# A change to a kernel

A Trainium2 kernel in raw Bass. Each change is traced through the code before it is run; then its result is given, and at the end why.

## The inputs

From the reference program:

~~~python
D_MODEL = 2048
BATCH = 1
SEQ = 512
DEPTH = 1
DEC_BATCH = 8
DEC_SEQ = 8
PAST_LEN = 4096
PAGE_SIZE = 128
H_RET = 4
DK_RET = 128
DV_RET = 256
H_GLA = 4
DK_GLA = 128
DV_GLA = 256
GLA_RANK = 16
GLA_TEMP = 16.0
D_MIX = H_RET * DV_RET + H_GLA * DV_GLA
CHUNK = 64
ROPE_BASE = 10000.0
PEER_HEADS = 8
PEER_NKEYS = 128
PEER_DQ = 256
PEER_TOPK = 16
PEER_BLOCK = 128
N_EXPERTS = PEER_NKEYS * PEER_NKEYS
EPS = 1e-6
IN_SPLITS = (H_RET * DK_RET, H_RET * DK_RET, H_RET * DV_RET, H_RET * DV_RET,
             H_GLA * DK_GLA, H_GLA * DK_GLA, H_GLA * DV_GLA, H_GLA * DV_GLA, GLA_RANK)
D_IN = sum(IN_SPLITS)
IN_CUTS = tuple(int(c) for c in np.cumsum(IN_SPLITS)[:-1])
kernel_name = "hymba_retnet_gla_peer_step"
_drawn_inputs = setup_inputs
def setup_inputs(seed: int = 0) -> dict:
    key = jax.random.key(seed)
    ks = jax.random.split(key, 20)
    n = jax.random.normal
    f32 = jnp.float32
    return {
        "x_prompt": n(ks[0], (BATCH, SEQ, D_MODEL), f32),
        "x_sample": n(ks[1], (DEC_BATCH, DEC_SEQ, D_MODEL), f32),
        "state_ret": 0.5 * n(ks[2], (DEPTH, DEC_BATCH, H_RET, DK_RET, DV_RET), f32),
        "state_gla": 0.5 * n(ks[3], (DEPTH, DEC_BATCH, H_GLA, DK_GLA, DV_GLA), f32),
        "w_norm_mix": 1.0 + 0.01 * n(ks[4], (DEPTH, D_MODEL), f32),
        "w_in": n(ks[5], (DEPTH, D_MODEL, D_IN), f32) * D_MODEL ** -0.5,
        "w_gla_a2": n(ks[6], (DEPTH, GLA_RANK, H_GLA * DK_GLA), f32) * GLA_RANK ** -0.5,
        "b_gla_a": 0.1 * n(ks[7], (DEPTH, H_GLA * DK_GLA), f32),
        "gn_ret_w": 1.0 + 0.01 * n(ks[8], (DEPTH, H_RET, DV_RET), f32),
        "gn_ret_b": 0.01 * n(ks[9], (DEPTH, H_RET, DV_RET), f32),
        "gn_gla_w": 1.0 + 0.01 * n(ks[10], (DEPTH, H_GLA, DV_GLA), f32),
        "w_out": n(ks[11], (DEPTH, D_MIX, D_MODEL), f32) * D_MIX ** -0.5,
        "w_norm_ffn": 1.0 + 0.01 * n(ks[12], (DEPTH, D_MODEL), f32),
        "w_pq": n(ks[13], (DEPTH, D_MODEL, PEER_HEADS * PEER_DQ), f32) * D_MODEL ** -0.5,
        "sub_keys1": n(ks[14], (DEPTH, PEER_HEADS, PEER_NKEYS, PEER_DQ // 2), f32) * (PEER_DQ // 2) ** -0.5,
        "sub_keys2": n(ks[15], (DEPTH, PEER_HEADS, PEER_NKEYS, PEER_DQ // 2), f32) * (PEER_DQ // 2) ** -0.5,
        "u_tab": n(ks[16], (DEPTH, N_EXPERTS, D_MODEL), f32) * D_MODEL ** -0.5,
        "v_tab": 0.5 * n(ks[17], (DEPTH, N_EXPERTS, D_MODEL), f32),
        "w_norm_final": 1.0 + 0.01 * n(ks[18], (D_MODEL,), f32),
    }
def setup_inputs(seed=0):
    import zlib
    import numpy as np
    out = dict(_drawn_inputs(seed))
    spreads = {}
    factors = {'gn_ret_w': 131.441,
     'gn_ret_b': 123.162,
     'gn_gla_w': 130.406,
     'w_norm_final': 182.834,
     'w_norm_ffn': 34.981}
    for name, (base, spread) in spreads.items():
        noise = np.random.default_rng([zlib.crc32(name.encode()), seed]).standard_normal(out[name].shape)
        drawn = base * np.exp(spread * noise) if base else spread * noise
        out[name] = __import__('jax').numpy.asarray(drawn.astype(out[name].dtype))
    for name, factor in factors.items():
        out[name] = (out[name] * factor).astype(out[name].dtype)
    return out
~~~

## The kernel

This version passes the check below. Parts that the changes do not touch are left out, as marked.

~~~python
# ... lines 1 to 3 stand in the diff
from concourse import mybir
F32 = mybir.dt.float32
F32R = mybir.dt.float32r
U32 = mybir.dt.uint32
ALU = mybir.AluOpType
ACT = mybir.ActivationFunctionType
AX = mybir.AxisListType
P = 128
D = 2048
KT = D // P
SEQ, NSEQ, LSEQ = 512, 8, 8
NSMP = NSEQ * LSEQ
TILES = SEQ // P + 1
PTILES = TILES - 1
TP = TILES * P
PAST = 4096
EPS = 1e-6
H, DK, DV = 4, 128, 256
RANK, TEMP = 16, 16.0
PROJ = 2 * (2 * H * DK + 2 * H * DV)
NB = 512
KQ = 4
QR, KR, VR, GR, QG, KG, VG, GG = 0, 512, 1024, 2048, 3072, 3584, 4096, 5120
SUB, BLK = 8, 32
LOG_A_MIN = -20.0
EXP_MAX = 80.0
HEADS, NKEYS, TOPK, DQ = 8, 128, 16, 128
HK = HEADS * TOPK
# ... lines 32 to 39 left out
NGATHER = HK + HK // 2
# ... lines 41 to 50 left out
class Steps:
    def __init__(self, eng, sem):
        self.eng, self.sem, self.base, self.n, self.offset = eng, sem, 0, 0, 0
# ... lines 54 to 62 left out
def bcast(ap, axis, count):
    shape = list(ap.shape)
    shape.insert(axis, count)
    return ap.unsqueeze(axis).broadcast_to(shape)
class Alloc:
    def __init__(self, nc, ctx, name):
        self.nc, self.ctx, self.name, self.sems = nc, ctx, name, []
        ctx.callback(self.clear)
    def clear(self):
        for sem in self.sems:
            self.nc.gpsimd.sem_clear(sem)
        self.nc.all_engine_barrier()
    def sb(self, name, shape, dt=F32):
        return self.ctx.enter_context(self.nc.sbuf_tensor(f"{self.name}_{name}", shape, dt))
    def ps(self, name, shape):
        return self.ctx.enter_context(self.nc.psum_tensor(f"{self.name}_{name}", shape, F32))
    def sem(self, name):
        self.sems.append(self.ctx.enter_context(self.nc.semaphore(f"{self.name}_{name}")))
        return self.sems[-1]
    def gpsimd_dma_sem(self, name):
        return self.nc.alloc_semaphore(f"{self.name}_{name}")
def newton_rsqrt(nc, dve, out, mean, root, tmp):
# ... lines 85 to 90 left out
    dve(nc.vector.tensor_scalar(tmp, tmp, -0.5, 1.5, ALU.mult, ALU.add))
    dve.wait()
# ... lines 93 to 99 stand in the diff
        a = Alloc(nc, ctx, name)
        if dense is None:
# ... lines 102 to 118 stand in the diff
        if w_col_dram is not None:
            w_col = a.sb("w_col", [P, KT])
            ss, mean, root, rstd, tmp = (a.sb(s, [P, TILES]) for s in ("ss", "mean", "root", "rstd", "tmp"))
            w_col_in, squared, meaned, rooted, normed, dstep = (
                a.sem(s) for s in ("w_col_in", "squared", "meaned", "rooted", "normed", "dstep"))
        if late:
            junk, halved = a.sb("junk", [P, D]), a.sem("halved")
        if row is not None:
            row_stored = a.gpsimd_dma_sem("row_stored")
        if small is not None:
            sraw = X[1][:]
            shi, slo = (w[0][:].rearrange("p k n -> p (k n)") for w in (whi, wlo))
            half = [turn[0][:].rearrange("p a b -> p (a b)"), turn[1][:, 0, :]]
            spread = [turn[2][0:RANK, t, :] for t in range(PTILES)] + [turn[1][0:RANK, 1, 0:NSMP]]
            sstage, slow = junk[0:RANK, 0:SEQ + NSMP], junk[0:RANK, D // 2:D // 2 + NSMP]
# ... lines 134 to 137 left out
        if residual is not None:
            rstep, squared = a.sem("rstep"), a.sem("squared")
# ... lines 140 to 162 left out
        def _(sp):
            def load_x(t):
                wait(sp, turned, 4 * (t - 1))
                if late:
                    wait(sp, squared, t - 1)
                if row is not None and t > 1 and t % 2 == 0:
                    sp.wait_ge(row_stored, 16)
                R = tile_rows(t)
                sp.dma_start(X[t % 2][0:R, :], src[t * P:t * P + R, :]).then_inc(x_in[t % 2], 16)
# ... lines 172 to 179 stand in the diff
            load(0, 3)
            for t in range(2, TILES):
                load_x(t)
            if small is not None:
                sp.wait_ge(turned, 4 * PTILES)
                sp.wait_ge(squared, PTILES)
                sp.dma_start(sraw, small[0].rearrange("p k n -> p (k n)")).then_inc(small_in, 16)
# ... lines 187 to 192 stand in the diff
                pool.wait_ge(normed, 1)
                pool.dma_start(row[0], X[0][:]).then_inc(row_stored, 16)
                pool.wait_ge(normed, TILES)
                for x in range(2):
                    pool.dma_start(row[1, x * NSMP:(x + 1) * NSMP, :], X[PTILES % 2][0:NSMP, :]).then_inc(row_stored, 16)
                pool.wait_ge(row_stored, 48)
        @block.scalar
        def _(act):
            def root_of_mean(t):
                R, at = tile_rows(t), slice(t, t + 1)
                nc.scalar.activation(junk[0:R, :], X[t % 2][0:R, :], ACT.Square, accum_out=ss[0:R, at]).then_inc(squared, 1)
                act.wait_ge(meaned, t + 1)
                nc.scalar.activation(root[0:R, at], mean[0:R, at], ACT.Sqrt).then_inc(rooted, 1)
            def split_rows_hi(t, b):
                g, R = 4 * t + b, tile_rows(t)
                act.wait_ge(turned, g + 1)
# ... lines 209 to 218 left out
            def split_hi(blk, q):
                act.wait_ge(raw_in[q], 16 * (blk + 1))
                if q < KQ - 1:
                    wait(act, unit_done, (KQ - 1) * (blk - 1) + q + 1)
                else:
                    wait(act, bank_done, TILES * blk)
                nc.scalar.copy(whi[q][:], raw[q][:]).then_inc(hi_done, 1)
            def load_residual(blk, t):
                R = tile_rows(t)
                act.dma_start(resid[t][0:R, :], residual[t * P:t * P + R, bass.ds(blk * NB, NB)]).then_inc(resid_in[t], 16)
            def evacuate(blk, t):
# ... lines 230 to 243 left out
                act.dma_start(dst[t * P:(t + 1) * P, bass.ds(blk * NB, NB)], stage[t][:]).then_inc(stored[t], 16)
                if residual is not None:
                    nc.scalar.activation(resid[t][:], stage[t][:], ACT.Square,
                                         accum_out=squares[:, blk, t:t + 1]).then_inc(squared, 1)
                    act.wait_ge(squared, TILES * blk + t + 1)
                    if blk < blocks - 1:
                        load_residual(blk + 1, t)
            if ident_dram is not None:
                act.dma_start(ident[:], ident_dram).then_inc(ident_in, 16)
            if w_col_dram is not None:
                act.dma_start(w_col[:], w_col_dram).then_inc(w_col_in, 16)
# ... lines 255 to 267 stand in the diff
                root_of_mean(0)
            for t in range(1, TILES):
                for b in range(4):
                    split_rows_hi(t, b)
                if late:
                    act.wait_ge(x_in[t % 2], 16 * (t // 2 + 1))
# ... lines 274 to 276 left out
            evacuate(0, PTILES)
            def block(blk):
                for q in range(1, KQ):
# ... lines 280 to 285 left out
            if small is not None:
                act.wait_ge(small_in, 16)
                act.wait_ge(unit_done, (KQ - 1) * (blocks - 1) + 1)
                nc.scalar.copy(shi, sraw).then_inc(small_hi, 1)
                act.wait_ge(small_done, 1)
                nc.scalar.copy(sstage[:, 0:SEQ], half[0][0:RANK, :]).then_inc(small_copied, 1)
                nc.scalar.copy(slow, half[1][0:RANK, NSMP:P]).then_inc(small_copied, 1)
                act.wait_ge(small_copied, 2)
                act.wait_ge(small_scaled, 2)
                act.dma_start(small[1], sstage).then_inc(small_stored, 16)
# ... lines 296 to 301 left out
        def _(vec):
            dve = Steps(vec, dstep) if w_col_dram is not None else None
            def norm_late(t):
                R, at = tile_rows(t), slice(t, t + 1)
                vec.wait_ge(squared, t + 1)
                nc.vector.tensor_scalar(mean[0:R, at], ss[0:R, at], 1.0 / D, EPS, ALU.mult, ALU.add).then_inc(meaned, 1)
# ... lines 308 to 311 left out
            def norm_all():
                dve(nc.vector.tensor_reduce(ss[:], squares[:].rearrange("p b t -> p t b"), AX.X, ALU.add))
                dve.wait()
                nc.vector.tensor_scalar(mean[:], ss[:], 1.0 / D, EPS, ALU.mult, ALU.add).then_inc(meaned, 1)
# ... lines 316 to 318 left out
            def scale(t):
                R, at = tile_rows(t), slice(t, t + 1)
                vec.wait_ge(x_in[t % 2], 16 * (t // 2 + 1))
                nc.vector.tensor_scalar(X[t % 2][0:R, :], X[t % 2][0:R, :], rstd[0:R, at], None, ALU.mult).then_inc(normed, 1)
# ... lines 323 to 335 left out
            def split_lo(blk, q):
                vec.wait_ge(hi_done, KQ * blk + q + 1)
                nc.vector.tensor_tensor(wlo[q][:], raw[q][:], whi[q][:].bitcast(F32), ALU.subtract).then_inc(lo_done, 1)
# ... lines 339 to 397 left out
            if small is not None:
# ... lines 399 to 406 left out
                nc.vector.tensor_tensor(sstage[:, SEQ:SEQ + NSMP], half[1][0:RANK, 0:NSMP], slow, ALU.add).then_inc(small_summed, 1)
# ... lines 408 to 414 left out
        def _(pe):
            def turn_rows(t, b):
                g, R = 4 * t + b, tile_rows(t)
                if b == 0:
                    if scaled:
                        pe.wait_ge(normed, t + 1)
                    else:
                        pe.wait_ge(x_in[t % 2], 16 * (t // 2 + 1))
# ... lines 423 to 426 left out
                ins.then_inc(turned, 1)
            def products(blk, q, t):
                if q == 0:
                    wait(pe, staged, TILES * (blk - 1) + t + 1)
                for k in range(ks):
                    kk = q * ks + k
                    first, end = kk == 0, kk == KT - 1
# ... lines 434 to 443 left out
            def steady(blk):
                for q in range(KQ):
                    if small is not None and isinstance(blk, int) and q == KQ - 1:
                        small_products()
                    pe.wait_ge(lo_done, KQ * blk + q + 1)
# ... lines 449 to 464 left out
            if ident_dram is not None:
# ... lines 466 to 468 left out
            for t in range(TILES):
                for q in range(KQ):
# ... lines 471 to 475 left out
            middle(pe, steady)
            steady(blocks - 1)
# ... lines 478 to 484 stand in the diff
        a = Alloc(nc, ctx, name)
        qk_r = a.sb("qk_r", [P, 8, DK])
        v_r = a.sb("v_r", [P, H, DV])
        g_r = a.sb("g_r", [P, H * DV])
        qk_g = a.sb("qk_g", [P, 8, DK])
        v_g = a.sb("v_g", [P, H, DV])
# ... lines 491 to 513 stand in the diff
        rb = a.sb("rb", [P, 8, DK // 2])
        kd, kd_s = a.sb("kd", [P, H, DK]), a.sb("kd_s", [NSMP, H, DK])
        qT = a.sb("qT", [P, H, P])
# ... lines 517 to 537 left out
        klr, klr_s = a.sb("klr", [P, H, DK]), a.sb("klr_s", [NSMP, H, DK])
        qc_s = a.sb("qc_s", [P, H, NSMP])
        sdec, sdec_s = a.sb("sdec", [P, H]), a.sb("sdec_s", [P, H, NSEQ])
        S8 = [a.sb(f"S8_{s}", [P, NSEQ, DV]) for s in range(2)]
        qm = a.sb("qm", [P, NSEQ * (NSMP + LSEQ)])
        km = a.sb("km", [NSMP, NSEQ, DK])
        tr = [a.ps(f"tr{b}", [P, 4, P]) for b in range(2)]
        sc = a.ps("sc", [P, 4 * P])
        op = [a.ps(f"o{b}", [P, 2, DV]) for b in range(2)]
        st = [a.ps(f"st{b}", [P, 2, DV]) for b in range(2)]
# ... lines 548 to 555 stand in the diff
        (z_made, z_log, la_made, args_made, decays_made, g_turned, g_weighted, g_scored, g_masked, g_out, g_read, kl_turned,
         kl_copied, g_squared, g_silu, g_mixed) = (a.sem(s) for s in (
             "z_made", "z_log", "la_made", "args_made", "decays_made", "g_turned", "g_weighted", "g_scored", "g_masked",
             "g_out", "g_read", "kl_turned", "kl_copied", "g_squared", "g_silu", "g_mixed"))
        st_made, st_used, var_made, root_made, s_silu, s_mixed = (
            a.sem(s) for s in ("st_made", "st_used", "var_made", "root_made", "s_silu", "s_mixed"))
        o_made, o_copied, q_masked, k_masked = (a.sem(s) for s in ("o_made", "o_copied", "q_masked", "k_masked"))
        r_mix_stored, g_mix_stored, s_mix_stored = (
            a.gpsimd_dma_sem(f"{n}_mix_stored") for n in ("r", "g", "s"))
        s8_in = [a.gpsimd_dma_sem(f"s8_in{s}") for s in range(2)]
        s8_out = [a.gpsimd_dma_sem(f"s8_out{s}") for s in range(2)]
        final_out, dstep, astep = a.sem("final_out"), a.sem("dstep"), a.sem("astep")
        block = ctx.enter_context(nc.Block())
        def rows(t):
            return NSMP if t == SMP else P
        def front(t):
            return 0 if t == SMP else t + 1
        def heads_at(t):
            return (None, None) if t == PTILES - 1 else (2 * front(t), 2 * front(t) + 1)
        st_order, sums_order = [], []
        for t in [SMP] + list(range(PTILES)):
# ... lines 577 to 589 left out
        def seg(t, kind):
            R = rows(t)
            G = R // BLK
            size = {"D": H * G * 4 * BLK, "O1": H * BLK, "O2": 2 * H * BLK, "O3": 3 * H * BLK,
                    "Q8": H * R, "QO": 3 * H * BLK, "QC": H * R, "KL": H * R}
            at = 0
            for k, n in size.items():
                if R == NSMP and k in ("O1", "O2", "O3", "QO"):
                    continue
                if k == kind:
# ... lines 600 to 606 stand in the diff
                flat = buf[:].rearrange("p a b -> p (a b)") if len(buf.shape) == 3 else buf[:]
                R = rows(t)
                sp.dma_start(flat[0:R, :], proj[t * P:t * P + R, col:col + 1024]).then_inc(sem, 16)
# ... lines 610 to 625 left out
                wait(sp, g_mixed, t)
                part(g_g, g_g_in, t, GG)
# ... lines 628 to 635 stand in the diff
            load_qk_r(0)
            for g in range(2):
# ... lines 638 to 641 left out
            for n in range(3):
                sp.dma_start(gnb[:, n, :], gn[n].partition_broadcast(P)).then_inc(norm_in, 16)
            load_qk_r(1)
            load_vg_g(0)
            for t in range(1, PTILES):
                load_vg_r(t)
                load_qk_g(t)
# ... lines 649 to 654 stand in the diff
            sp.dma_start(new_states[0][1].rearrange("h d v -> d h v"), S_g[:]).then_inc(final_out, 16)
            sp.wait_ge(final_out, 32)
        @block.gpsimd
        def _(pool):
            def move_in(n):
                s, group, h = n % 2, n // H, n % H
                wait(pool, s8_out[s], 16 * (n // 2))
                pool.dma_start(S8[s][:], states[group][:, h].rearrange("b d v -> d b v")).then_inc(s8_in[s], 16)
            def move_out(n):
                s, group, h = n % 2, n // H, n % H
                pool.wait_ge(st_used, st_at["head", n, 1] + 1)
                pool.dma_start(new_states[1][group][:, h].rearrange("b d v -> d b v"), S8[s][:]).then_inc(s8_out[s], 16)
                if n + 2 < 2 * H:
                    move_in(n + 2)
            def store_r(t):
                pool.wait_ge(r_mixed, t + 1)
                pool.dma_start(mix[t * P:(t + 1) * P, 0:1024], out[:, 0, :]).then_inc(r_mix_stored, 16)
            def store_g(t):
                pool.wait_ge(g_mixed, t + 1)
                pool.dma_start(mix[t * P:(t + 1) * P, 1024:2048], out[:, 1, :]).then_inc(g_mix_stored, 16)
            def store_samples(group):
                pool.wait_ge(s_mixed, group + 1)
                pool.dma_start(mix[SEQ:SEQ + NSMP, group * 1024:(group + 1) * 1024],
                               out_s[group][:].rearrange("p h v -> p (h v)")).then_inc(s_mix_stored, 16)
            pool.wait_ge(z_log, 1)
# ... lines 680 to 684 left out
            for t in range(PTILES):
# ... lines 686 to 694 left out
                    store_samples(0)
                store_r(t + 1)
                move_out(y)
            for s in range(2):
                pool.wait_ge(s8_out[s], 16 * H)
            pool.wait_ge(r_mix_stored, 16 * PTILES)
            pool.wait_ge(g_mix_stored, 16 * PTILES)
            pool.wait_ge(s_mix_stored, 32)
        @block.scalar
        def _(act):
            step = Steps(act, astep)
            def copy_qk(t):
                n, cols = front(t), slice(0, rows(t))
# ... lines 708 to 731 left out
            def squares(t):
# ... lines 733 to 796 left out
        def _(vec):
            d = Steps(vec, dstep)
            tt, mult, sub = nc.vector.tensor_tensor, ALU.mult, ALU.subtract
# ... lines 800 to 806 left out
            def rotate(t):
# ... lines 808 to 810 left out
                x1, x2 = qk_r[0:R, :, 0:64], qk_r[0:R, :, 64:128]
# ... lines 812 to 849 left out
            def decay_args(t):
# ... lines 851 to 856 left out
                D = seg(t, "D").rearrange("p (b s j) -> p b s j", s=4, j=BLK)
# ... lines 858 to 878 left out
            def weigh(t):
# ... lines 880 to 883 left out
                D = seg(t, "D").rearrange("p (b s j) -> p b s j", s=4, j=BLK)
                qs, ks = tr[0][:, :, cols], tr[1][:, :, cols]
# ... lines 886 to 901 left out
                tt(h3(seg(t, "KL")), h3(seg(t, "KL")), ks, mult).then_inc(g_weighted, 1)
# ... lines 903 to 931 left out
            def mask_head(k):
# ... lines 933 to 938 left out
                q, ks = ((qdT_s[:, h, :], kd_s[:, h, :]), (qc_s[:, h, :], klr_s[:, h, :]))[group]
                wait(vec, o_made, k)
                diagonal = qm[:].rearrange("p (b x) -> p b x", x=NSMP + LSEQ)[:, :, 0:LSEQ]
# ... lines 942 to 948 stand in the diff
                vec.wait_ge(o_made, k + 1)
                for pair in range(2):
# ... lines 951 to 966 left out
            def var_r(t):
# ... lines 968 to 984 left out
                tt(var[0:R, :], var[0:R, :], tmp[0:R, :], ALU.add).then_inc(var_made, 1)
            def var_g(t):
                R = rows(t)
                vec.wait_ge(g_squared, PTILES if t == SMP else t + 1 + (t == PTILES - 1))
# ... lines 989 to 994 left out
            def finish_r(t):
# ... lines 996 to 998 left out
                if t != SMP:
                    wait(vec, r_mix_stored, 16 * t)
# ... lines 1001 to 1011 left out
                if t == 0:
                    vec.wait_ge(norm_in, 48)
# ... lines 1014 to 1017 left out
                if t == SMP:
                    vec.wait_ge(s_silu, 1)
                    tt(o, o, g_s[0][:], mult).then_inc(s_mixed, 1)
                else:
                    vec.wait_ge(r_silu, t + 1)
                    tt(o, o, g_r[:], mult).then_inc(r_mixed, 1)
# ... lines 1024 to 1093 left out
        def _(pe):
# ... lines 1095 to 1128 left out
            def score_g(t):
# ... lines 1130 to 1132 left out
                D = seg(t, "D").rearrange("p (h g s j) -> p h g s j", h=H, s=4, j=BLK)
# ... lines 1134 to 1194 left out
            def states_head(k, half):
                pe.wait_ge(k_masked, k + 1)
# ... lines 1197 to 1230 left out
def constants():
# ... lines 1232 to 1235 left out
    rope = np.stack([np.cos(ang.astype(np.float64)), np.sin(ang.astype(np.float64))], 1)
    rope = rope.reshape(TILES, P, 2, DK // 2).transpose(1, 0, 2, 3)
# ... lines 1238 to 1248 left out
    ok_s, mask_rs, qdec_s, kdec_s = masks(LSEQ, NSEQ)
    keep = np.ones((P, H, P))
    keep[:, :, 0] = 0
    keep_s = np.ones((P, H * NSEQ, LSEQ))
    keep_s[:, :, 0] = 0
    seq = np.arange(NSMP)[None, :] // LSEQ == np.arange(NSEQ)[:, None]
    out = dict(ident=np.eye(P), rope=rope, mask_r=mask_r, mask_rs=mask_rs, qdec=qdec, qdec_s=qdec_s, kdec=kdec,
               kdec_s=kdec_s, causal=ok, causal_s=ok_s, keep=keep.reshape(P, -1), keep_s=keep_s.reshape(P, -1),
# ... lines 1257 to 1262 stand in the diff
        self.raw = [a.sb(f"raw{s}", [P, KT, P]) for s in range(2)]
        self.hi = [a.sb(f"whi{s}", [P, KT, P], F32R) for s in range(2)]
        self.lo = [a.sb(f"wlo{s}", [P, KT, P], F32R) for s in range(2)]
        self.raw_in = [a.sem(f"raw_in{s}") for s in range(2)]
        self.hi_done, self.lo_done, self.done = a.sem("hi_done"), a.sem("lo_done"), a.sem("unit_done")
    def widen(self, a):
        for s in range(2, U_RAW):
            self.raw.append(a.sb(f"raw{s}", [P, KT, P]))
            self.raw_in.append(a.sem(f"raw_in{s}"))
    def turn_to(self, first, per):
        self.first, self.per = first, per
    def all_done(self, m):
        return self.first + self.per * m
    def slot(self, n, s):
        return n % U_RAW if isinstance(n, int) and n < NKEYS else s
    def load(self, eng, n, s, table, at):
        wait(eng, self.lo_done, n + 1 - U_RAW if isinstance(n, int) and n < NKEYS else n - 1)
        s = self.slot(n, s)
        eng.dma_start(self.raw[s][:].rearrange("p a b -> p (a b)"),
                      table[bass.ds(at, 1)].rearrange("a p x -> (a p) x")).then_inc(self.raw_in[s], 16)
    def split_hi(self, act, n, s):
        raw = self.slot(n, s)
        act.wait_ge(self.raw_in[raw], filled(n, s))
        wait(act, self.done, self.all_done(n - self.first - 1))
        self.nc.scalar.copy(self.hi[s][:], self.raw[raw][:]).then_inc(self.hi_done, 1)
# ... lines 1288 to 1303 left out
    at = bass.ds(c, 1)
    sp.dma_start(big[0][:, 0:CH * ND], hidden[at].rearrange("c p a t -> (c p) (a t)")).then_inc(w_in, 16)
    sp.dma_start(big[1][:, 0:CH * ND], G[at].rearrange("c p g a t -> (c p) (g a t)")).then_inc(w_in, 16)
def experts_hidden(nc, name, c, ident, un, big, w_in, u_units, v_units, h_hi, h_lo, hidden, queries, keys, u_rows, h_rows, h_weight, expert_ids, dots, gates0, G):
# ... lines 1308 to 1310 left out
    B, groups = 4, ND // 4
    starts, steps = [0, 8, 16, 32, 48], [1, 1, 2, 2, 2]
# ... lines 1313 to 1322 stand in the diff
                return t, (n - starts[t]) // steps[t]
        return None, None
    def gate_groups(n):
        if not first_gate <= n < after_gates:
            return range(0)
        at, of = n - first_gate, after_gates - first_gate
        return range(groups * at // of, groups * (at + 1) // of)
    with ExitStack() as ctx:
        a = Alloc(nc, ctx, name)
# ... lines 1332 to 1334 left out
        h_row = [a.sb(f"h_row{n}", [P, D]) for n in range(2)]
        row = [a.sb(f"row{s}", [P, D]) for s in range(U_ROWS)]
# ... lines 1337 to 1362 left out
        keys_in, q_in, const_in, turned, q_copied, scored, s_copied, found, exps_in, exps = (
            a.sem(x) for x in ("keys_in", "q_in", "const_in", "turned", "q_copied", "scored", "s_copied", "found", "exps_in", "exps"))
# ... lines 1365 to 1370 left out
        row_in = [a.gpsimd_dma_sem(f"row_in{s}") for s in range(U_ROWS)]
        block = ctx.enter_context(nc.Block())
        @block.sync
        def _(sp):
# ... lines 1375 to 1379 left out
            def load_q(t):
                wait(sp, turned, 4 * t)
# ... lines 1382 to 1388 left out
            sp.dma_start(iota[:], c["iota"]).then_inc(const_in, 16)
            for n in range(2):
                sp.dma_start(h_row[n][:], h_rows[n]).then_inc(const_in, 16)
# ... lines 1392 to 1686 left out
class Gathers:
    def __init__(self, nc, a, table, expert_ids, per):
        self.nc, self.table, self.ids, self.per = nc, table, expert_ids, per
        self.row = [a.sb(f"row{s}", [P, D]) for s in range(ROWS)]
        self.id = [a.sb(f"id{j}", [P, 1], U32) for j in range(per)]
        self.row_in = [a.gpsimd_dma_sem(f"row_in{s}") for s in range(ROWS)]
        self.ids_set, self.row_used, self.carried = a.sem("ids_set"), a.sem("row_used"), a.sem("gather_carried")
# ... lines 1694 to 1705 left out
    mult = ALU.mult
# ... lines 1707 to 1863 left out
def finish(nc, name, ident, sums, w_row, acc, accg, X, y):
    with ExitStack() as ctx:
        a = Alloc(nc, ctx, name)
        X = {0: accg[0], 1: X, 2: a.sb("x2", [P, D]), 3: a.sb("x3", [P, D]), PTILES: accg[1]}
# ... lines 1868 to 1871 left out
        loaded = [a.sem(f"loaded{t}") for t in (2, 3)]
        w_in, turned, summed, squared, meaned, rooted, done, stored, dstep, half_added, moved = (
            a.sem(s) for s in ("w_in", "turned", "summed", "squared", "meaned", "rooted", "done", "stored",
# ... lines 1875 to 1878 left out
        def _(sp):
            sp.dma_start(W[:], w_row.partition_broadcast(P)).then_inc(w_in, 16)
            for t in (2, 3):
                sp.dma_start(X[t][:], sums[t * P:(t + 1) * P, :]).then_inc(loaded[t - 2], 16)
            for n, t in enumerate(order):
                R = tile_rows(t)
                sp.wait_ge(done, n + 1)
                sp.dma_start(y[t * P:t * P + R, :], X[t][0:R, :]).then_inc(stored, 16)
            sp.wait_ge(stored, 16 * TILES)
        @block.tensor
        def _(pe):
            for t in range(1, PTILES):
                for b in range(4):
# ... lines 1892 to 1895 left out
                    ins.then_inc(turned, 1)
        @block.scalar
        def _(act):
            def square(n, t):
# ... lines 1900 to 1904 left out
                wait(act, squared, n)
                nc.scalar.activation(junk[0:R, :], X[t][0:R, :], ACT.Square, accum_out=ss[0:R, at]).then_inc(squared, 1)
# ... lines 1907 to 1913 left out
        def _(vec):
            v, d = nc.vector, Steps(vec, dstep)
            def add(t):
                if t == PTILES:
                    vec.wait_ge(moved, 1)
                    v.tensor_tensor(X[t][0:NSMP, :], X[t][0:NSMP, :], half[:], ALU.add).then_inc(summed, 1)
                    return
                if t > 1:
                    vec.wait_ge(loaded[t - 2], 16)
                for b in range(4):
                    g = 4 * (t - 1) + b
                    vec.wait_ge(turned, g + 1)
                    x = X[t][:, 512 * b:512 * (b + 1)].rearrange("p (k f) -> p k f", k=4)
                    v.tensor_tensor(x, x, bank[g % 8][:], ALU.add).then_inc(half_added, 1)
            def norm(n):
                t = order[n]
                R, at = tile_rows(t), slice(n, n + 1)
                vec.wait_ge(squared, n + 1)
                v.tensor_scalar(mean[0:R, at], ss[0:R, at], 1.0 / D, EPS, ALU.mult, ALU.add).then_inc(meaned, 1)
# ... lines 1933 to 1937 left out
                v.scalar_tensor_tensor(X[t][0:R, :], X[t][0:R, :], rstd[0:R, at], W[0:R, :], ALU.mult,
# ... lines 1939 to 1943 left out
def build(nc, x, w, consts, keys, tables, states, outs):
    def scratch(name, shape):
        return nc.dram_tensor(name, shape, F32, kind="Internal").ap()
    proj, alr = scratch("proj", (TP, PROJ)), scratch("alr", (RANK, SEQ + NSMP))
    mix, sums = scratch("mix", (TP, D)), scratch("sums", (TP, D))
    queries, h_rows = scratch("queries", (TP, D)), scratch("h_rows", (2, P, D))
    hidden, G = scratch("hidden", (NCH, P, CH, ND)), scratch("gate_mat", (NCH, P, NG, CH, GT))
    with ExitStack() as ctx:
# ... lines 1952 to 1960 stand in the diff
            project(nc, "queries", ident, None, sums, w["pq"], queries, w_col_dram=w["norm_ffn_cols"], squares=squares, row=h_rows,
                    dense=dense)
            shared = Alloc(nc, ctx, "units")
            un, big, w_in = Units(nc, shared), [shared.sb(f"big{n}", [P, NKEYS * GT]) for n in range(2)], shared.sem("w_in")
            experts_hidden(nc, "hidden", consts, ident, un, big, w_in, tables["u_units"], tables["v_units"], *dense, hidden, queries, keys, tables["u_rows"], h_rows,
                           w["norm_ffn"], expert_ids, dots, gates0, G)
        acc, accg = sb("acc", [P, KT, ND]), [sb(f"accg{x}", [P, D]) for x in range(2)]
        X, early = sb("sums1", [P, D]), shared.sem("sums_early")
        outputs(nc, "outputs", un, big, w_in, tables["v_units"], hidden, G, tables["v_rows"], expert_ids, dots, acc, accg, sums, X, early)
        finish(nc, "finish", ident, sums, w["norm_final"], acc, accg, X, outs["y"])
def kernel(**inputs):
    import concourse.bacc as bacc
    from concourse.bass_utils import run_bass_kernel_spmd
# ... lines 1974 to 1980 left out
        return nc.dram_tensor(name, shape, F32, kind="ExternalOutput").ap()
# ... lines 1982 to 1986 left out
    alr = np.zeros((D, P), np.float32)
# ... lines 1988 to 2009 left out
    consts = {k: put(f"const_{k}", a) for k, a in constants().items()}
    states = (put("state_ret", g["state_ret"][0]), put("state_gla", g["state_gla"][0]))
    outs = {
# ... lines 2013 to 2022 left out
~~~

## The check

Each version is built for the chip and then run in the instruction-level simulator with its race detector on. The run must end, and the outputs must be finite and agree with the reference within bounds. A version can fail by a data race, a semaphore race, a deadlock, NaN or inf, wrong values, a read of memory that it has not written, or a refusal by the build. The simulator fills memory that was never written with NaN and refuses most reads of bytes that still belong to an earlier tile.

## Change 1, to the kernel above

~~~diff
--- before.py
+++ after.py
@@ -1,3 +1,4 @@
+import math
 from contextlib import ExitStack
 import numpy as np
 import concourse.bass as bass
@@ -93,7 +94,7 @@
     dve(nc.vector.tensor_tensor(out, out, tmp, ALU.mult))
     dve.wait()
 def project(nc, name, ident, ident_dram, src, w_dram, dst, w_col_dram=None, late=False, squares=None, row=None, small=None,
-            residual=None, dense=None):
+            residual=None, dense=None, first=None, ahead=None):
     blocks, ks = w_dram.shape[0], KT // KQ
     scaled = squares is not None and residual is None
     with ExitStack() as ctx:
@@ -102,17 +103,18 @@
             hi, lo = (a.sb(f"rows_{p}", [P, KT, cols], F32R) for p, cols in (("hi", TP), ("lo", SEQ)))
         else:
             hi, lo = (a.sb(f"rows_{p}", [P, KT, cols], F32R) for p, cols in (("hi", 2 * P), ("lo", P)))
-        raw = [a.sb(f"raw{s}", [P, ks, NB]) for s in range(KQ)]
+        raw = [first.raw if first is not None and s == 0 else a.sb(f"raw{s}", [P, ks, NB]) for s in range(KQ)]
         whi = [a.sb(f"whi{s}", [P, ks, NB], F32R) for s in range(KQ)]
         wlo = [a.sb(f"wlo{s}", [P, ks, NB], F32R) for s in range(KQ)]
         stage = [a.sb(f"stage{t}", [P, NB]) for t in range(TILES)]
         low_half = a.sb("low_half", [NSMP, NB])
-        X = [a.sb(f"x{s}", [P, D]) for s in range(2)]
+        x0 = ahead.x0 if ahead is not None else first.x if first is not None else a.sb("x0", [P, D])
+        X = [x0, a.sb("x1", [P, D]) if first is None else first.x1]
         acc = [a.ps(f"acc{t}", [P, NB]) for t in range(TILES)]
         turn = [a.ps(f"turn{b}", [P, 4, P]) for b in range(3)]
-        raw_in = [a.sem(f"raw_in{s}") for s in range(KQ)]
+        raw_in = [first.raw_in if first is not None and s == 0 else a.sem(f"raw_in{s}") for s in range(KQ)]
         stored = [a.sem(f"stored{t}") for t in range(TILES)]
-        x_in = [a.sem(f"x_in{s}") for s in range(2)]
+        x_in = [first.x_in if first is not None and s == 0 else a.sem(f"x_in{s}") for s in range(2)]
         hi_done, lo_done, unit_done, bank_done, staged, low_copied, zeroed = (
             a.sem(s) for s in ("hi_done", "lo_done", "unit_done", "bank_done", "staged", "low_copied", "zeroed"))
         ident_in, turned, rows_hi, rows_lo = (a.sem(s) for s in ("ident_in", "turned", "rows_hi", "rows_lo"))
@@ -172,8 +174,9 @@
             def load(blk, q):
                 wait(sp, lo_done, KQ * (blk - 1) + q + 1)
                 sp.dma_start(raw[q][:], w_dram[blk, q]).then_inc(raw_in[q], 16)
-            load_x(0)
-            load(0, 0)
+            if first is None:
+                load_x(0)
+                load(0, 0)
             load(0, 1)
             load_x(1)
             load(0, 2)
@@ -187,6 +190,10 @@
             with sp.Fori(1, blocks) as blk:
                 for q in range(KQ):
                     load(blk, q)
+            if ahead is not None:
+                sp.wait_ge(turned, 4 * TILES)
+                sp.wait_ge(squared, TILES)
+                ahead.load(sp)
         if row is not None:
             @block.gpsimd
             def _(pool):
@@ -255,13 +262,13 @@
             if scaled:
                 act.wait_ge(meaned, 1)
                 nc.scalar.activation(root[:], mean[:], ACT.Sqrt).then_inc(rooted, 1)
-            if residual is not None:
-                for t in range(TILES):
-                    load_residual(0, t)
             act.wait_ge(zeroed, 1)
             split_hi(0, 0)
             for b in range(4):
                 split_rows_hi(0, b)
+            if residual is not None:
+                for t in range(TILES):
+                    load_residual(0, t)
             for q in range(1, KQ):
                 split_hi(0, q)
             if late:
@@ -478,7 +485,7 @@
 def evacuate_all(blk, tile):
     for t in range(TILES):
         tile(blk, t)
-def mixer(nc, name, c, ident, proj, alr_dram, w_a2, gn, states, new_states, mix):
+def mixer(nc, name, c, ident, proj, alr_dram, mc, gn, states, new_states, mix, follow):
     W = 4 * P
     SMP = PTILES
     with ExitStack() as ctx:
@@ -491,23 +498,15 @@
         g_g = a.sb("g_g", [P, H * DV])
         v_s = [a.sb(f"v_s{g}", [NSMP, H, DV]) for g in range(2)]
         g_s = [a.sb(f"g_s{g}", [NSMP, H * DV]) for g in range(2)]
-        rope = a.sb("rope", [P, TILES, 2, DK // 2])
+        rope, wa2, kdec_s, keep_s = mc.rope, mc.a2, mc.kdec_s, mc.keep_s
+        qdec_s, mask_rs, causal_s, seq_rows = mc.qdec_s, mc.mask_rs, mc.causal_s, mc.seq_rows
         mask_r = a.sb("mask_r", [P, H, P])
-        mask_rs = a.sb("mask_rs", [NSMP, H, NSMP])
         qdec = a.sb("qdec", [P, H, P])
-        qdec_s = a.sb("qdec_s", [P, H, NSMP])
         kdec = a.sb("kdec", [P, H])
-        kdec_s = a.sb("kdec_s", [NSMP, H])
         causal = a.sb("causal", [P, P])
-        causal_s = a.sb("causal_s", [NSMP, NSMP])
         keep = a.sb("keep", [P, W])
-        keep_s = a.sb("keep_s", [P, H * NSMP])
-        seq_rows = a.sb("seq_rows", [NSMP, NSEQ])
         gnb = a.sb("gnb", [P, 3, H * DV])
-        wa2 = a.sb("wa2", [RANK + 1, H * DK])
         alr = a.sb("alr", [RANK + 1, SEQ + NSMP])
-        consts_s = [(wa2, w_a2), (rope, c["rope"]), (kdec_s, c["kdec_s"]), (keep_s, c["keep_s"]),
-                    (qdec_s, c["qdec_s"]), (mask_rs, c["mask_rs"]), (causal_s, c["causal_s"]), (seq_rows, c["seq_rows"])]
         consts = [(keep, c["keep"]), (kdec, c["kdec"]), (qdec, c["qdec"]), (mask_r, c["mask_r"]), (causal, c["causal"])]
         rot = a.sb("rot", [P, 8, DK])
         ra = a.sb("ra", [P, 8, DK // 2])
@@ -548,8 +547,9 @@
         zo = a.ps("zo", [P, W])
         qk_r_in, v_r_in, g_r_in, qk_g_in, v_g_in, g_g_in, smp_in = (
             a.sem(f"{n}_in") for n in ("qk_r", "v_r", "g_r", "qk_g", "v_g", "g_g", "smp"))
-        const_s_in, const_in, norm_in, alr_in, ones_set, zeros_set = (
-            a.sem(s) for s in ("const_s_in", "const_in", "norm_in", "alr_in", "ones_set", "zeros_set"))
+        const_s_in, n_consts_s = mc.loaded, len(mc.sources)
+        const_in, norm_in, alr_in, ones_set, zeros_set = (
+            a.sem(s) for s in ("const_in", "norm_in", "alr_in", "ones_set", "zeros_set"))
         (rotated, k_decayed, r_turned, r_copied, q_decayed, r_scored, r_masked, r_out, r_read, r_silu, r_mixed) = (
             a.sem(s) for s in ("rotated", "k_decayed", "r_turned", "r_copied", "q_decayed", "r_scored", "r_masked", "r_out",
                                "r_read", "r_silu", "r_mixed"))
@@ -600,7 +600,7 @@
                     return dec[front(t) % 2][:, at:at + n]
                 at += n
             return at
-        n_consts_s, n_consts = len(consts_s), len(consts)
+        n_consts = len(consts)
         @block.sync
         def _(sp):
             def part(buf, sem, t, col):
@@ -628,8 +628,6 @@
             sp.wait_ge(ones_set, 1)
             sp.dma_start(alr[0:RANK, :], alr_dram).then_inc(alr_in, 16)
             load_qk_r(SMP)
-            for tile_, src in consts_s:
-                sp.dma_start(tile_[:], src).then_inc(const_s_in, 16)
             load_qk_g(SMP)
             for tile_, src in consts:
                 sp.dma_start(tile_[:], src).then_inc(const_in, 16)
@@ -649,6 +647,10 @@
                 if t + 1 < PTILES:
                     load_qk_r(t + 1)
                 load_vg_g(t)
+            sp.wait_ge(r_mix_stored, 16)
+            sp.wait_ge(g_mix_stored, 16)
+            follow.load_rows(sp, mix)
+            follow.load_weights(sp)
             sp.wait_ge(st_used, st_at["ret", PTILES - 1] + 1)
             sp.dma_start(new_states[0][0].rearrange("h d v -> d h v"), S_r[:]).then_inc(final_out, 16)
             sp.wait_ge(st_used, st_at["gla", PTILES - 1] + 1)
@@ -942,7 +944,7 @@
                 nc.vector.tensor_copy(diagonal, q.rearrange("p (b i) -> p b i", i=LSEQ)).then_inc(q_masked, 1)
                 if k > 0:
                     vec.wait_ge(st_made, st_at["head", k - 1, 1] + 1)
-                tt(km[:], bcast(ks, 1, NSEQ), bcast(seq_rows[:], 2, DK), mult).then_inc(k_masked, 1)
+                tt(km[:], bcast(ks, 1, NSEQ), bcast(seq_rows, 2, DK), mult).then_inc(k_masked, 1)
             def step_head(k, half):
                 group, h = k // H, k % H
                 vec.wait_ge(st_made, st_at["head", k, half] + 1)
@@ -1257,6 +1259,35 @@
                seq_cols=np.broadcast_to(seq[None], (P, NSEQ, NSMP)), seq_rows=seq.T,
                iota=np.broadcast_to(np.arange(P)[None], (P, P)))
     return {k: np.ascontiguousarray(v, dtype=f) for k, v in out.items()}
+class MixerConstants:
+    def __init__(self, a, c, w_a2):
+        self.x0, at = a.sb("x0", [P, D]), 0
+        views = []
+        for R, shape in ((RANK + 1, (H * DK,)), (P, (TILES, 2, DK // 2)), (NSMP, (H,)), (P, (H * NSMP,)), (P, (H, NSMP)),
+                         (NSMP, (H, NSMP)), (NSMP, (NSMP,)), (NSMP, (NSEQ,))):
+            view = self.x0[0:R, at:at + math.prod(shape)]
+            at += math.prod(shape)
+            names = "abc"[0:len(shape)]
+            if len(shape) > 1:
+                view = view.rearrange(f"p ({' '.join(names)}) -> p {' '.join(names)}", **dict(zip(names, shape)))
+            views.append(view)
+        self.a2, self.rope, self.kdec_s, self.keep_s, self.qdec_s, self.mask_rs, self.causal_s, self.seq_rows = views
+        self.sources = [(self.a2, w_a2), (self.rope, c["rope"]), (self.kdec_s, c["kdec_s"]), (self.keep_s, c["keep_s"]),
+                        (self.qdec_s, c["qdec_s"]), (self.mask_rs, c["mask_rs"]), (self.causal_s, c["causal_s"]),
+                        (self.seq_rows, c["seq_rows"])]
+        self.loaded = a.sem("loaded")
+    def load(self, sp):
+        for tile_, src in self.sources:
+            sp.dma_start(tile_, src).then_inc(self.loaded, 16)
+class FirstOperands:
+    def __init__(self, a, w_dram, x1):
+        self.w_dram, self.x1 = w_dram, x1
+        self.raw, self.x = a.sb("raw", [P, KT // KQ, NB]), a.sb("x", [P, D])
+        self.raw_in, self.x_in = a.sem("raw_in"), a.sem("x_in")
+    def load_weights(self, sp):
+        sp.dma_start(self.raw[:], self.w_dram[0, 0]).then_inc(self.raw_in, 16)
+    def load_rows(self, sp, src):
+        sp.dma_start(self.x[:], src[0:P, :]).then_inc(self.x_in, 16)
 class Units:
     def __init__(self, nc, a):
         self.nc, self.first, self.per = nc, 0, 1
@@ -1313,10 +1344,11 @@
     first_gate, after_gates = 64, NKEYS - 7
     order = [0, PTILES] + list(range(1, PTILES))
     def gathers(n):
-        spread = [(0, 0), (17, 0), (first_gate, 70), (NKEYS, NGATHER)]
+        spread = [(0, 0), (17, 0), (first_gate, 70), (NKEYS - 3, NGATHER)]
         for (n0, g0), (n1, g1) in zip(spread, spread[1:]):
             if n0 <= n < n1:
                 return range(g0 + (g1 - g0) * (n - n0) // (n1 - n0), g0 + (g1 - g0) * (n + 1 - n0) // (n1 - n0))
+        return range(0)
     def step_at(n):
         for t in range(TILES):
             if starts[t] <= n < starts[t] + 8 * steps[t] and (n - starts[t]) % steps[t] == 0:
@@ -1952,9 +1984,14 @@
         def sb(name, shape, dt=F32, on=ctx):
             return on.enter_context(nc.sbuf_tensor(name, shape, dt))
         ident, squares = sb("ident", [P, P]), sb("squares", [P, D // NB, TILES])
-        project(nc, "in_proj", ident, consts["ident"], x, w["in"], proj, w_col_dram=w["norm_mix"], late=True, small=(w["alr"], alr))
-        mixer(nc, "mixer", consts, ident, proj, alr, w["a2"], w["gn"], states, outs["states"], mix)
-        project(nc, "out_proj", ident, None, mix, w["out"], sums, squares=squares, residual=x)
+        with ExitStack() as early:
+            constants_in = MixerConstants(Alloc(nc, early, "ahead"), consts, w["a2"])
+            project(nc, "in_proj", ident, consts["ident"], x, w["in"], proj, w_col_dram=w["norm_mix"], late=True,
+                    small=(w["alr"], alr), ahead=constants_in)
+            with ExitStack() as over:
+                first = FirstOperands(Alloc(nc, over, "out_first"), w["out"], constants_in.x0)
+                mixer(nc, "mixer", consts, ident, proj, alr, constants_in, w["gn"], states, outs["states"], mix, first)
+                project(nc, "out_proj", ident, None, mix, w["out"], sums, squares=squares, residual=x, first=first)
         expert_ids, gates0, dots = sb("expert_ids", [P, NGATHER], U32), sb("gates0", [P, NGATHER]), sb("dots", [P, NGATHER])
         with ExitStack() as rows:
             dense = [rows.enter_context(nc.sbuf_tensor(f"dense_{p}", [P, KT, ND], F32R, side="right")) for p in ("hi", "lo")]
~~~

### Trace

1. The hunks, in order.
- `import math` is added.
- `project` gains `first` and `ahead`. `raw[0]`, `X[0]`, `X[1]`, `raw_in[0]` and `x_in[0]` may come from outside.
- On SP, `load_x(0)` and `load(0, 0)` run only if `first is None`. With `ahead`, SP ends with two waits and `ahead.load(sp)`.
- ACT's `load_residual(0, t)` moves behind the first `split_hi` and four `split_rows_hi`.
- `mixer`: eight constants become views of `mc`. `const_s_in` becomes `mc.loaded`, their DMAs leave SP, and SP gains two waits plus `follow.load_rows` and `follow.load_weights`. `seq_rows[:]` becomes `seq_rows`.
- New classes `MixerConstants` (x0, `loaded`) and `FirstOperands` (raw, x, `raw_in`, `x_in`).
- `gathers(n)` ends its last segment at 125 and then returns `range(0)`.
- `build` nests the stacks `early` and `over`.

2. Views in x0. Elements per partition: a2 512, rope 5*2*64 = 640, kdec_s 4, keep_s 256, qdec_s 4*64 = 256, mask_rs 256, causal_s 64, seq_rows 8. The sum is 1996, under 2048, and the offsets 0, 512, 1152, 1156, 1412, 1668, 1924, 1988 do not overlap. Shapes and row counts match the removed `a.sb` lines one for one, and the unpack order matches the shape tuple. The one-dimensional shapes skip `rearrange`; the others get "p (a b) -> p a b" or the three-letter form with every size named. All views are fp32 and start at partition 0, so alignment holds.

3. Is x0 still read when the constants land? In in_proj, X[0] takes tiles t = 0, 2, 4. Its readers are ACT's `Square` over `X[t % 2]` (incrementing `squared`) and PE's transposes (`ins.then_inc(turned, 1)`). SP waits `turned` 4*5 = 20 and `squared` 5. PE increments in order and the skill's PSUM page has matmuls completing in program order, so 20 covers t = 4, b = 3. ACT is strict FIFO and increments `squared` on completion of the five squares. DVE's `scale` belongs to `scaled`, which is False here because `squares` is None. The earlier x_in DMA into X[0] for t = 4 is ordered through PE's `x_in` wait. `sraw` is X[1], `shi`/`slo` are weight slots and `sstage` is in `junk`, so the small path does not touch X[0]. This overwrite is ordered.

4. Can those SP waits hang? They follow the `Fori` loads. The turning of all rows happens before the block loops on PE, and the squares run just before and in ACT's t loop, so both counts are reached without anything SP does later. No cycle.

5. Who waits for the constants? Eight DMAs give `loaded` 8*16 = 128, and `n_consts_s` is `len(mc.sources)` = 8, as before. The reading waits are on left-out lines but use the names `const_s_in` and `n_consts_s`, both still bound before use. The sem belongs to the `early` Alloc, so in_proj's `clear` leaves it alone, even with DMAs still in flight. The full count is needed, which satisfies the skill's DMA page on shared completion sems.

6. Handed operands in out_proj. Are the counts kept? `x_in[0]` gets 16 in the mixer, then t = 2 gives 32 and t = 4 gives 48; PE waits 16*(t//2+1) = 16, 32, 48. `raw_in[0]` gets 16 from `load_weights`, then 16 per block; `split_hi` waits 16*(blk+1). Skipping both initial loads therefore removes exactly what was added. `raw` is [P, 4, 512], the same shape as the other slots. The source slice `w_dram[0, 0]` is what `load(0, 0)` read, and `src[0:P, :]` is what `load_x(0)` read.

7. X[1] of out_proj is x0, which held the constants. `load_x(1)` writes it on SP with no wait on `turned` (4*0). The mixer's Block ends and its Alloc's `clear` runs `all_engine_barrier` before out_proj starts, so every compute reader of the constants is behind it. Closed.

8. Is mix[0:128, :] complete when SP reads it? Columns 0:1024 come from `store_r(0)` and 1024:2048 from `store_g(0)`. SP waits 16 on each sem. Could the 16 be met by parts of stores 0 and 1? `store_r(1)` waits `r_mixed` 2; `finish_r(1)` waits `r_mix_stored` 16*1 before its work. So store 1 is issued only once store 0 has its full 16, and the count is unambiguous. The matching wait in the g finish is on a left-out line. Even so, `out[:, 1, :]` is a single buffer, whose rewriting for tile 1 must wait for store 0 in a kernel that passes. Sample stores use rows 512 up and a separate sem. The read is ordered.

9. Does SP hang there? By that point SP has issued all its tile loads. Pool's stores need only mixed results; the remaining SP work is the final states, which Pool does not wait for. No cycle.

10. Clears at the end. out_proj's clear ends in a barrier, then `over` clears `raw_in`/`x_in` on Pool and barriers, then `early` clears `loaded`. All DMAs on these were fully awaited: 48 for x, every block's 16 for raw, 128 for the constants. Names (`ahead_x0`, `out_first_raw`, `out_first_x`) are distinct. The later local `early` is bound only after the `with`.

11. The residual move. `load_residual(0, t)` waits for nothing. The instructions now ahead of it need `raw_in`, `zeroed` and `turned`, none of which depends on `resid_in`; the residual is consumed in DVE's `add_residual`, after products and so later. ACT issues the DMAs before its first `evacuate`. No cycle.

12. `gathers`. For n = 64..124: 122 gathers over 61 steps, exactly two per n: n = 64 gives 70, 71; n = 124 gives 190, 191. The segment starts at 70 where (17..63) ends, so each g in 0..191 occurs once. For n = 125..127 the range is empty instead of None, so iteration is legal. The earlier rate was 122/64, already two in most steps. The ids needed are those of tiles 0 and PTILES, whose steps start at 0 and 8 in `starts`; g = 70 still begins at 64. The use sites are left out; the function stays monotone and complete.

13. Space. out_proj holds the same tiles as before (raw0, x0, x1 moved outward), and so does in_proj. The mixer gains raw 8 KiB + x 8 KiB + x0 8 KiB and loses 7984 B, about 16 KiB net. Printed mixer tiles come to roughly 103 KiB and the two `dec` buffers, by their segments (4736 elements), would add about 37 KiB; lines 517 to 537 hide the rest, so the total cannot be formed. This stays the open risk against about 208 KiB.

14. `bcast(seq_rows, 2, DK)`: `seq_rows` is already an AP of [64, 8], so `shape` and `unsqueeze` apply and the result is [64, 8, 128], as `km`. Other uses slice APs, which `half[0][0:RANK, :]` already does.

15. Weighing. No fault was found. The riskiest access is the constants' DMA into x0 during in_proj, closed by `sp.wait_ge(turned, 4 * TILES)` and `sp.wait_ge(squared, TILES)`; next is the read of mix, closed by the two 16 waits with `wait(vec, r_mix_stored, 16 * t)`. The residue is mixer space. The forecast is that the version passes.

Verdict before the run: it passes the check (chance of passing: 82 in 100).

### Result

The version passed the check. It also gave the right result on a Trainium2 chip.

## Why change 1 passed

A near version deadlocked:

~~~text
DeadlockException: Deadlock detected!
simulate(): machine quiescent with 25 timeline(s) still parked — deadlock:
  Core 0: DVE waits for PL, PL waits for DVE.
  The program has branches, so an instruction said to be still to come may never run.
  Core 0: DVE is stuck at I-2313 (TensorScalarPtr, kernel.py:1004): mixer_r_mix_stored (Sem190) is 0 and must be >= 16. PL I-1793 (DMACopy, kernel.py:672) would add 16, but PL is stuck at it; 2 more instructions would add to it.
  Core 0: PL is stuck at I-1793 (DMACopy, kernel.py:672): mixer_r_mixed (Sem163) is 1 
~~~

From that version to this one:

~~~diff
--- before.py
+++ after.py
@@ -561,6 +561,6 @@
             a.sem(s) for s in ("st_made", "st_used", "var_made", "root_made", "s_silu", "s_mixed"))
         o_made, o_copied, q_masked, k_masked = (a.sem(s) for s in ("o_made", "o_copied", "q_masked", "k_masked"))
-        r_mix_stored, g_mix_stored, s_mix_stored, mix0_stored = (
-            a.gpsimd_dma_sem(f"{n}_mix_stored") for n in ("r", "g", "s", "first"))
+        r_mix_stored, g_mix_stored, s_mix_stored = (
+            a.gpsimd_dma_sem(f"{n}_mix_stored") for n in ("r", "g", "s"))
         s8_in = [a.gpsimd_dma_sem(f"s8_in{s}") for s in range(2)]
         s8_out = [a.gpsimd_dma_sem(f"s8_out{s}") for s in range(2)]
@@ -648,5 +648,6 @@
                     load_qk_r(t + 1)
                 load_vg_g(t)
-            sp.wait_ge(mix0_stored, 32)
+            sp.wait_ge(r_mix_stored, 16)
+            sp.wait_ge(g_mix_stored, 16)
             follow.load_rows(sp, mix)
             follow.load_weights(sp)
@@ -670,8 +671,8 @@
             def store_r(t):
                 pool.wait_ge(r_mixed, t + 1)
-                pool.dma_start(mix[t * P:(t + 1) * P, 0:1024], out[:, 0, :]).then_inc(r_mix_stored if t > 0 else mix0_stored, 16)
+                pool.dma_start(mix[t * P:(t + 1) * P, 0:1024], out[:, 0, :]).then_inc(r_mix_stored, 16)
             def store_g(t):
                 pool.wait_ge(g_mixed, t + 1)
-                pool.dma_start(mix[t * P:(t + 1) * P, 1024:2048], out[:, 1, :]).then_inc(g_mix_stored if t > 0 else mix0_stored, 16)
+                pool.dma_start(mix[t * P:(t + 1) * P, 1024:2048], out[:, 1, :]).then_inc(g_mix_stored, 16)
             def store_samples(group):
                 pool.wait_ge(s_mixed, group + 1)
@@ -699,8 +700,7 @@
             for s in range(2):
                 pool.wait_ge(s8_out[s], 16 * H)
-            pool.wait_ge(r_mix_stored, 16 * (PTILES - 1))
-            pool.wait_ge(g_mix_stored, 16 * (PTILES - 1))
+            pool.wait_ge(r_mix_stored, 16 * PTILES)
+            pool.wait_ge(g_mix_stored, 16 * PTILES)
             pool.wait_ge(s_mix_stored, 32)
-            pool.wait_ge(mix0_stored, 32)
         @block.scalar
         def _(act):
~~~

The change makes SP read `mix` rows 0 to 127 inside the mixer, so it needs proof that store 0 has landed in both column halves. The easiest break is in how that proof is counted.

`r_mix_stored` already has another waiter. DVE runs `wait(vec, r_mix_stored, 16 * t)` in `finish_r(t)`, where `t` = 1 needs the 16 from store 0. The passing version keeps `.then_inc(r_mix_stored, 16)` for every tile and lets SP wait on the same semaphores with 16 each.

The near version sent tile 0's increments to `mix0_stored` (`r_mix_stored if t > 0 else mix0_stored`) but left the DVE wait as it was. Its message shows the result. DVE is stuck at I-2313 with `mixer_r_mix_stored` at 0, needing 16. PL is stuck at I-1793 with `mixer_r_mixed` at 1. That fits `store_r(1)`, whose `pool.wait_ge(r_mixed, t + 1)` needs 2. Only `finish_r(1)` would supply it.

The 16 is also unambiguous. `store_r(1)` needs `finish_r(1)`, which needs all 16 of store 0, so no partial counts mix. The skill's DMA page says only the full count means landed. For the g half, DVE's wait is on a left-out line.

The rule, from the code: a semaphore's increments must still reach every count its waiters use, from work that does not itself stand behind that wait.

The trace in hindsight. Step 8 decided it: it tied SP's 16 to `wait(vec, r_mix_stored, 16 * t)`, the very wait of the near version's message. Step 9 is false in "Pool's stores need only mixed results". On Pool's queue `store_r(2)` also stands behind `move_out(y)`, which holds `pool.wait_ge(st_used, ...)`. The mixed results in turn need earlier store counts, which is the cycle that the near version closed. The g half of step 8 rested on a left-out line. Step 5's `const_s_in` waits, step 12's use sites and step 13's space total rested on left-out lines too. The pass settles that the kernel fits and that these orders hold in the simulator; the correct chip result was reported separately.

To carry over. When a new reader waits on a store's completion, or a store's increment is moved to another semaphore, list every existing wait on the old semaphore and recount it, including the wait that guards reuse of the source buffer.
